# A change to a kernel

A Trainium2 kernel in Tile. Each change is traced through the code before it is run; then its result is given, and at the end why.

## The inputs

From the reference program:

~~~python
D_MODEL = 1024
BATCH = 1
SEQ = 256
DEPTH = 1
N_META = 16
HEAD_DIM = 64
ATTN_HEADS = (D_MODEL // 2) // HEAD_DIM
KV_HEADS = 2
GQA_GROUP = ATTN_HEADS // KV_HEADS
ATTN_WIDTH = ATTN_HEADS * HEAD_DIM
KV_WIDTH = KV_HEADS * HEAD_DIM
LRU_WIDTH = D_MODEL // 2
LRU_BLOCKS = 8
LRU_BLOCK = LRU_WIDTH // LRU_BLOCKS
LRU_C = 8.0
CONV_WIDTH = 4
WINDOW = 128
BLOCK = 128
PAD = BLOCK - N_META
MIX_WIDTH = ATTN_WIDTH + LRU_WIDTH
IN_WIDTH = ATTN_WIDTH + 2 * KV_WIDTH + 2 * LRU_WIDTH
D_FF = 4 * D_MODEL
EPS = 1e-6
NEG = -1e30
HEAD_DIM_2 = 128
N_HEADS_MOBA = 8
N_HEADS_GDN = 8
MOBA_WIDTH = N_HEADS_MOBA * HEAD_DIM_2
GDN_WIDTH = N_HEADS_GDN * HEAD_DIM_2
MOBA_BLOCK = 256
MOBA_TOPK = 3
MOBA_Q_CHUNK = 32
GDN_CHUNK = 64
ROPE_THETA = 10000.0
D_FF_2 = -(-8 * D_MODEL // (3 * 256)) * 256
PLE_DIM = 256
IN_SIZES = (MOBA_WIDTH, MOBA_WIDTH, MOBA_WIDTH, 3 * GDN_WIDTH, GDN_WIDTH,
            N_HEADS_GDN, N_HEADS_GDN, D_MODEL, D_MODEL)
IN_WIDTH_2 = int(sum(IN_SIZES))
def setup_inputs(seed=0):
    out = dict(first_inputs(seed))
    for name, value in second_inputs(seed + 1).items():
        if name != "x":
            out[name + "_2"] = value
    return out
def setup_inputs(seed=0):
    import zlib
    import numpy as np
    out = dict(_drawn_inputs(seed))
    spreads = {}
    factors = {'b_a': 30.738, 'b_x': 8.0, 'attn_sinks': 8.0}
    for name, (base, spread) in spreads.items():
        noise = np.random.default_rng([zlib.crc32(name.encode()), seed]).standard_normal(out[name].shape)
        drawn = base * np.exp(spread * noise) if base else spread * noise
        out[name] = __import__('jax').numpy.asarray(drawn.astype(out[name].dtype))
    for name, factor in factors.items():
        out[name] = (out[name] * factor).astype(out[name].dtype)
    return out
~~~

## The kernel

This version passes the check below. Parts that the changes do not touch are left out, as marked.

~~~python
from contextlib import ExitStack
import numpy as np
import concourse.bass as bass
from concourse import mybir
from concourse._compat import with_exitstack
F32 = mybir.dt.float32
F32R = mybir.dt.float32r
BF16 = mybir.dt.bfloat16
AF = mybir.ActivationFunctionType
ALU = mybir.AluOpType
AX = mybir.AxisListType
PSUM = bass.MemoryType.PSUM
P = 128
D = 1024
KD = D // P
T = 256
NM = 16
GW = 544
TM = T + NM
EPS = 1e-6
NEG = -1e30
NW, NR, NG = 9, 4, 36
TAILS = [5, 5, 5, 5]
HOP, AHEAD, SLACK, LEAD, URGENT = 0.2, 1.2, 0.0, 1.6, 2
ADD, SUB, MUL, MAX = ALU.add, ALU.subtract, ALU.mult, ALU.max
CST = {}
# ... lines 27 to 31 left out
NCST = _off
VEC = {}
_off = 0
for _n, _w in (("conv_w", 16), ("conv_b", 4), ("b_a", 4), ("b_x", 4), ("lam", 4), ("conv2", 96), ("gdn", 1)):
    VEC[_n] = (_off, _w)
    _off += _w
NVEC = _off
ROWS = {"g_pre_mix": 0, "g_post_mix": 1, "g_pre_ffn": 2, "g_post_ffn": 3, "ln_pre_mix": 4,
        "ln_post_mix": 5, "ln_pre_ffn": 6, "ln_post_ffn": 7, "ln_ple": 8}
WARM = 30
DHI, DCP = 0.0, 1.0
FIRST = "x0 x1 x2 x3 k0 k1 q0 q1 y0 y1"
MIXED = "01234567"
ORDER = "0 ga 1 2 3 pa z gb"
SAME = dict(act=0.1, dve=0.12, pool=0.1, pe=0.0, dma=0.0)
class Clock:
    def __init__(self):
        self.now = dict.fromkeys(("act", "dve", "pool", "pe", "dma"), 0.0)
        self.done, self.read, self.by = {}, {}, {}
        self.bank, self.user = {}, {}
    def of(self, *tiles):
        return max((self.done.get(t.tensor.name, 0.0) for t in tiles), default=0.0)
# ... lines 54 to 72 left out
def parts_of(x):
    n = x.tensor.name
    if not n.startswith("uT"):
        return [n]
    dims = [d[1] for d in x.ap[1:]]
    (k, c), m = divmod(x.offset, TM), dims[0] if len(dims) > 1 else 1
    return [f"{n}.{i}.{j}" for i in range(k // 4, (k + m - 1) // 4 + 1) for j in range(c // P, (c + dims[-1] - 1) // P + 1)]
class Timed:
    def __init__(self, clock, eng, name):
        self.clock, self.eng, self.name = clock, eng, name
# ... lines 83 to 117 left out
def griffin_then_moba_gdn_kernel(ctx: ExitStack, tc, a, out):
    nc = tc.nc
    clk = Clock()
    act, dve, pool, pe, dma = (Timed(clk, e, n) for e, n in (
        (nc.scalar, "act"), (nc.vector, "dve"), (nc.gpsimd, "pool"), (nc.tensor, "pe"), (nc.sync, "dma")))
    cp = ctx.enter_context(tc.tile_pool(name="cp", bufs=1))
    wp = ctx.enter_context(tc.tile_pool(name="wp", bufs=NW))
    hp = ctx.enter_context(tc.tile_pool(name="hp", bufs=1))
    pp = ctx.enter_context(tc.tile_pool(name="pp", bufs=8, space=PSUM))
    dp = ctx.enter_context(tc.tile_pool(name="dp", bufs=1, space=bass.MemoryType.DRAM))
    ctx.enter_context(tc.manual_schedule())
    def pt():
        t = pp.tile([P, 512], F32, tag="ps", name="ps")
        clk.bank[t.tensor.name] = 0.0
        return t
    def gt(n=512, dt=F32, nm="g"):
        return hp.tile([P, GW], dt, tag="g", name=nm, bufs=NG)[:, :n]
    def gr(nm="gr"):
        return [gt(dt=F32R, nm=nm) for _ in range(2)]
    def small(nm, shape, bufs=1):
        return hp.tile(list(shape), F32, tag=nm, name=nm, bufs=bufs)
    def a3(ap, n):
        return ap.rearrange("p (a b) -> p a b", a=n)
    def bc4(ap, n=4):
        return ap.unsqueeze(1).to_broadcast([P, n, ap.shape[1]])
    def bcr(ap, n, w=P):
        return ap.unsqueeze(2).to_broadcast([P, n, w])
    def blk(j):
        return slice(j * P, (j + 1) * P)
    def sub(tiles, k):
        if isinstance(tiles, list) and (k // 2 >= len(tiles) or tiles[k // 2] is None):
            return None
        return [x[:, (k % 2) * T:(k % 2 + 1) * T] for x in tiles[k // 2]]
    def mm(o, l, r, start=True, stop=True):
        pe.matmul(o, lhsT=l, rhs=r, start=start, stop=stop)
    def mm3(o, l, r, start, stop):
        mm(o, l[0], r[0], start, False)
        mm(o, l[0], r[1], False, False)
        mm(o, l[1], r[0], False, stop)
    def start_of(eng, src):
        return max(clk.now[eng], clk.of(src))
    def copy(dst, src):
        on_dve = start_of("dve", src) + (DCP if src.tensor.name in clk.bank else DHI)
        if on_dve < start_of("act", src):
            dve.tensor_copy(dst, src)
        else:
            act.activation(dst, src, AF.Copy)
    def hilo(src, hi, lo, eng=None):
        copy(hi, src)
        (eng or dve).tensor_tensor(lo, src, hi.bitcast(F32), op=SUB)
    def tr4(src):
        ps = pt()
        for j in range(4):
            pe.transpose(ps[:, blk(j)], src[:, blk(j)], ident)
        return ps
    ident = cp.tile([P, P], F32, name="ident")
    cst = cp.tile([P, NCST], F32, name="cst")
    vec = cp.tile([P, NVEC], F32, name="vec")
    bcv = cp.tile([P, 24], F32, name="bcv")
    mhalf = cp.tile([P, 8], F32, name="mhalf")
    ones = cp.tile([P, 1], F32, name="ones")
    def C(n, i=0, w=None):
        o, full = CST[n]
        return cst[:, o + i:o + i + (full if w is None else w)]
    def V(n, i, w=1):
        o, _ = VEC[n]
        return vec[:, o + i:o + i + w]
    jobs, posts, sides = [], [], []
    END = object()
    pos = dict(dma=0, prep=0, base=0, use=0, free=0)
    flat, raws, wts, half, extras, lows = [], {}, {}, [], {}, []
    def job(srcs, fn):
        jobs.append((srcs, fn))
    def weight_dma():
        i = pos["dma"]
        if i < len(flat):
            raws[i] = wp.tile([P, D], F32, tag="raw", name="raw", bufs=NR)
            clk.now["dma"] = max([clk.now["dma"]] + lows[i - NR:i - NR + 1] * (i >= NR))
            dma.dma_start(raws[i], flat[i])
            pos["dma"] += 1
            if i in extras:
                extras[i]()
    def split(i, j, src, hi, lo):
        hilo(src, hi, lo, pool if i < 2 and (i, j) != (0, 1) else dve)
    def prep():
        i = pos["prep"]
        if not half:
            assert i < pos["free"] + NW
            while pos["dma"] <= i:
                weight_dma()
            half[:] = [wp.tile([P, D], F32R, tag=n, name=n) for n in ("whi", "wlo")]
            split(i, 0, *[x[:, 0:512] for x in [raws[i]] + half])
            return
        split(i, 1, *[x[:, 512:D] for x in [raws.pop(i)] + half])
        lows.append(clk.of(half[1]))
        wts[i] = tuple(half)
        half.clear()
        pos["prep"] += 1
        while pos["dma"] < min(len(flat), pos["prep"] + NR):
            weight_dma()
    def arrival():
        return clk.of(raws[pos["prep"]]) if pos["prep"] in raws else 1e9
    def prefetch():
        while pos["prep"] < min(len(flat), pos["free"] + NW) and (
                pos["prep"] < pos["use"] + URGENT or
                max(clk.now["act"], clk.now["dve"], arrival()) < clk.now["pe"] + AHEAD):
            prep()
    def weight(j):
        i = pos["base"] + j
        pos["use"] = max(pos["use"], i + 1)
        while pos["prep"] <= i:
            prep()
        return wts[i]
    def free(j):
        pos["free"] = pos["base"] + j
        for i in [i for i in wts if i < pos["free"]]:
            del wts[i]
    def advance(s):
        y = next(s[1], END)
        if y is END:
            sides.remove(s)
        else:
            s[0] = () if y is None else y if isinstance(y, (tuple, list)) else (y,)
        return y is not END and y is not None
    def side(g, first=False):
        s = [(), g]
        sides.insert(0 if first else len(sides), s)
        advance(s)
    def tick(weights=True):
        for fn in posts[:]:
            posts.remove(fn)
            fn()
        for s in sides[:]:
            while s in sides and clk.of(*s[0]) + HOP <= clk.now["pe"] + (LEAD if isinstance(s[0], Soon) else SLACK):
                if not advance(s):
                    break
        if weights:
            prefetch()
    def idle():
        for fn in posts[:]:
            posts.remove(fn)
            fn()
        for s in [s for s in sides if not s[0]]:
            advance(s)
        todo = [s for s in sides if s[0]]
        if todo:
            s = min(todo, key=lambda s: clk.of(*s[0]))
            clk.now["pe"] = max(clk.now["pe"], clk.of(*s[0]) + HOP)
            advance(s)
        prefetch()
    def run():
        for srcs, _ in jobs:
            flat.extend(srcs)
        for srcs, fn in jobs:
            if pos["base"]:
                tick()
            fn()
            free(len(srcs))
            pos["base"] += len(srcs)
        while posts or sides:
            idle()
    def kview(w, n):
        return [[x[:, i * (D // n):(i + 1) * (D // n)] for i in range(n)] for x in w]
    def gain(n, scale=None, eng=dma):
        t = [gt(nm="gain") for _ in range(2)]
        for j in range(2):
            eng.dma_start(t[j], a["rows"][ROWS[n], j * 512:(j + 1) * 512].partition_broadcast(P))
            if scale is not None:
                pool.tensor_scalar(t[j], t[j], scale, None, op0=MUL)
        return t
    def pow_mhalf(dst, ss, scale, eps, eng):
        r, c = ss.shape
        ms = small("ms", (P, 8), 8)
        eng.tensor_scalar(ms[:r, :c], ss, scale, eps, op0=MUL, op1=ADD)
        pool.tensor_tensor(dst, ms[:r, :c], mhalf[:r, :c], op=ALU.pow)
    def sq_half(ss, j, src):
        r = src.shape[0]
        junk = hp.tile([P, 512], BF16, tag="junk", name="junk", bufs=2)
        act.activation(junk[:r], src, AF.Square, scale=1.0 / 32, accum_out=ss[:r, j:j + 1])
    def rstd(ss, r, eps):
        ms = small("ms", (P, 8), 8)
        dve.scalar_tensor_tensor(ms[:r, 0:1], in0=ss[:r, 0:1], scalar=eps, in1=ss[:r, 1:2], op0=ADD, op1=ADD)
        pool.tensor_tensor(ms[:r, 1:2], ms[:r, 0:1], mhalf[:r, 0:1], op=ALU.pow)
        return ms[:r, 1:2]
    def norm_of(hv, eps=EPS):
        ss = small("ss", (P, 2), 8)
        for j in range(2):
            sq_half(ss, j, hv[j])
        return rstd(ss, hv[0].shape[0], eps)
    def now(g):
        for _ in g:
            pass
    def u_T(us, dst, col):
        r = us[0].shape[0]
        for j in range(2):
            yield us[j]
            ps = a3(pt(), 4)
            for k in range(4):
                pe.transpose(ps[:, k, :r], us[j][:, blk(k)], ident[:r, :r])
            hilo(ps[:, :, :r], dst[0][:, 4 * j:4 * j + 4, col:col + r], dst[1][:, 4 * j:4 * j + 4, col:col + r])
    def uT_tiles():
        return [hp.tile([P, KD, TM], F32R, tag=f"uT{i}", name=f"uT{i}") for i in range(2)]
    def ws_pair(src, rhs, post):
        st = {}
        def fn(m):
            if m == 0:
                st["ps"] = pt()
            w = kview(weight(0), KD)
            for k in range(KD):
                mm3(st["ps"][:, m * T:(m + 1) * T], [x[k] for x in w], when(lambda: rhs(k)), k == 0, k == KD - 1)
                if k % 2:
                    tick()
            if m == 1:
                posts.append(lambda: post(st["ps"]))
        for m in range(2):
            job([src[m]], lambda m=m: fn(m))
    def ws_one(src, rhs, n, post):
        def fn():
            ps = pt()
            w = kview(weight(0), KD)
            for k in range(KD):
                mm3(ps[:, :n], [x[k] for x in w], rhs()(k), k == 0, k == KD - 1)
                if k % 2:
                    tick()
            posts.append(lambda: post(ps))
        job([src], fn)
    def tok_mm(ps, t, kk, w, u, cols=slice(0, 512)):
        w = kview(w, 2)
        for k in range(2):
            mm3(ps[t][:, 0:cols.stop - cols.start], [x[:, 2 * kk + k, blk(t)] for x in u], [x[k][:, cols] for x in w],
                kk == 0 and k == 0, kk == 3 and k == 1)
            tick()
    def tok_split(groups, after=None, cut=()):
# ... lines 351 to 353 left out
            def part(g, t, ks):
                u = U.get("next") or U["u"]
                for kk in ks:
                    c = 0
                    for x, n in zip(ps[g][t], widths[g]):
                        cols = slice(c, c + n)
                        tok_mm({t: x}, t, kk, weight(4 * g + kk), u, cols)
                        if kk == 3:
                            posts.append(lambda x=x, cols=cols: groups[g][1]({t: x}, t, *([cols] if cut else [])))
                        c += n
# ... lines 364 to 379 left out
    def when(u):
        while u() is None:
            idle()
        return u()
    def ko1(acc, w, u, j, t, first, last):
        mm3(acc[t][j], [x[:, blk(t)] for x in u], [x[j] for x in w], first, last)
    def ko(acc, src, u, first):
        def fn():
            if first:
                acc[:] = [[pt(), pt()] for t in range(2)]
            w = kview(weight(0), 2)
            for t in range(2):
                for j in range(2):
                    ko1(acc, w, when(u), j, t, first, False)
                    tick()
        job([src], fn)
    ready = {}
    tails = list(TAILS)
    def ko_tail(acc, srcs, us, chain):
# ... lines 399 to 412 left out
        job(list(srcs), fn)
    def chain_norm(g1, hv, eps, g2, dst, raw_T=False):
        def chain(acc, t, fin):
            ss = small("ss", (P, 2), 8)
# ... lines 417 to 424 left out
            yield Soon([ss])
            rs = rstd(ss, P, eps)
            yield Soon([rs])
            s2 = small("ss", (P, 2), 8)
            for j in range(2):
                dve.scalar_tensor_tensor(hv[t][j], in0=m[j], scalar=rs, in1=hv[t][j], op0=MUL, op1=ADD)
                if not raw_T:
                    sq_half(s2, j, hv[t][j])
            us = hv[t]
            if not raw_T:
                yield Soon([s2])
                rs = rstd(s2, P, EPS)
                us = []
                yield Soon([rs])
                for j in range(2):
                    us.append(gt(nm="u"))
                    dve.scalar_tensor_tensor(us[j], in0=hv[t][j], scalar=rs, in1=g2[j], op0=MUL, op1=MUL)
            yield from u_T(us, dst(), t * P)
            ready[t] = True
        return chain
    def softplus(dst, src, n):
        e = small("sp_e", (P, 16))[:, :n]
        act.activation(e, src, AF.Abs)
        act.activation(e, e, AF.Exp, scale=-1.0)
        s = small("sp_s", (P, 16))[:, :n]
        dve.tensor_scalar(s, e, 2.0, None, op0=ADD)
        dve.reciprocal(s, s)
        pool.tensor_tensor(s, s, e, op=MUL)
        s2 = small("sp_s2", (P, 16))[:, :n]
        pool.tensor_tensor(s2, s, s, op=MUL)
        p = small("sp_p", (P, 16))[:, :n]
        pool.tensor_scalar(p, s2, 2.0 / 19, None, op0=MUL)
        for c in (17, 15, 13, 11, 9, 7, 5, 3, 1):
            pool.tensor_scalar(p, p, 2.0 / c, None, op0=ADD)
            pool.tensor_tensor(p, p, s if c == 1 else s2, op=MUL)
        pool.tensor_scalar(s, src, 0.0, None, op0=MAX)
        pool.tensor_tensor(dst, s, p, op=ADD)
    def softmax4(parts, scale, sink, norm):
        mx = small("s_m", (P, 4), 4)
        sm = small("s_r", (P, 8), 4)
        for i, (s, src, mask, red) in enumerate(parts):
            dve.scalar_tensor_tensor(s, in0=src, scalar=scale, in1=mask, op0=MUL, op1=ADD)
            for x, (c0, c1) in red:
                dve.tensor_reduce(mx[:, c0:c1], x, axis=AX.X, op=MAX)
        if sink is not None:
            dve.tensor_tensor(a3(mx, 2), a3(mx, 2), sink, op=MAX)
        dve.tensor_scalar(mx, mx, -1.0, None, op0=MUL)
        yield mx
        for k, x in enumerate(norm):
            act.activation(x, x, AF.Exp, bias=mx[:, k:k + 1], accum_out=sm[:, k:k + 1])
        if sink is not None:
            dve.tensor_tensor(a3(mx, 2), a3(mx, 2), sink, op=ADD)
            act.activation(sm[:, 4:8], mx, AF.Exp)
        yield sm
        if sink is not None:
            dve.tensor_tensor(sm[:, 0:4], sm[:, 0:4], sm[:, 4:8], op=ADD)
        dve.reciprocal(sm[:, 0:4], sm[:, 0:4])
        for k, x in enumerate(norm):
            dve.tensor_scalar(x, x, sm[:, k:k + 1], None, op0=MUL)
        yield norm
    hh = [hp.tile([P, D], F32, name=f"h{t}") for t in range(2)]
    h = [[x[:, 0:512], x[:, 512:1024]] for x in hh]
    e_d = dp.tile([P, 2048], F32, name="e_d")
    praw = gt()
    wab = [gt() for i in range(2)]
    U = {}
    G = {}
    xmt = wp.tile([P, D], F32, tag="whi", name="xmt")
    xm = [xmt[:NM, j * 512:(j + 1) * 512] for j in range(2)]
    warm = gt(P, nm="warm")
    gc = small("gc", (P, KD))
    xT = [gt(GW, nm="xT") for _ in range(4)]
    dve.memset(warm, 1.0)
    dve.memset(mhalf, -0.5)
    dve.memset(ones, 1.0)
    hb, nl, spl, c4 = (small(n, (P, w)) for n, w in (("hb", 8), ("nl", 4), ("spl", 4), ("c4", 8)))
    def lru_consts():
        dve.tensor_scalar(hb, V("b_a", 0, 8), 0.5, None, op0=MUL)
        dve.tensor_scalar(nl, V("lam", 0, 4), -1.0, None, op0=MUL)
        softplus(spl, nl, 4)
        pool.tensor_scalar(c4[:, 0:4], spl, -4.0, None, op0=MUL)
        pool.tensor_scalar(c4[:, 4:8], spl, 4.0, None, op0=MUL)
    def vec_dma():
        dma.dma_start(vec, a["vec"])
    def attn_dma():
        dma.dma_start(bcv, a["bc"].partition_broadcast(P))
        dma.dma_start(cst[:, :400], a["cst"][:, :400])
    def cst_dma():
        dma.dma_start(cst[:, 400:], a["cst"][:, 400:])
    extras.update({4: lambda: dma.dma_start(wab[0], a["wab"][0]), 5: lambda: dma.dma_start(wab[1], a["wab"][1]),
                   7: attn_dma, 6: lambda: dma.dma_start(praw, a["pT"]), 20: cst_dma})
    pT = []
    S1 = dict(q=[], kv=[], mix=[None] * 8, att={}, lru=[], conv=[])
    def start():
        u = U["u"] = uT_tiles()
        def x_dma(i):
            dma.dma_start(xT[i], a["xT"][:, i * GW:(i + 1) * GW])
        def x_prep(k):
            x, g = xT[k // 2][:, (k % 2) * TM:(k % 2 + 1) * TM], gc[:, k:k + 1]
            act.activation(u[0][:, k, :], x, AF.Copy, scale=g)
            dve.scalar_tensor_tensor(u[1][:, k, :], in0=x, scalar=g, in1=u[0][:, k, :].bitcast(F32), op0=MUL, op1=SUB)
        act.dma_start(gc, a["gc"])
        x_dma(0)
        weight_dma()
        for i in (1, 2, 3):
            x_dma(i)
        weight_dma()
        dma.dma_start(xmt[:NM], a["meta"])
        dma.dma_start(ident, a["ident"])
        dma.dma_start(hh[0], a["x"][0:P, :])
        weight_dma()
        dma.dma_start(hh[1], a["x"][P:T, :])
        vec_dma()
        weight_dma()
        ps = pt()
        for _ in range(WARM):
            mm(ps[:, 0:P], warm, warm)
        x_prep(0)
        x_prep(1)
        prep()
        x_prep(2)
        x_prep(3)
        prep()
        for k in range(4, 8):
            x_prep(k)
        side(rms())
    def rms():
        dg = gt(TM, nm="dg")
        rows = ((xm, 0, NM), (h[0], NM, P), (h[1], NM + P, P))
        sq = []
        for hv, c, r in rows:
            yield hv
            sq.append(small("ss", (P, 2), 8))
            for j in range(2):
                sq_half(sq[-1], j, hv[j])
            yield sq[-1], ident
            rs = rstd(sq[-1], r, EPS)
            dve.tensor_scalar(dg[:r, c:c + r], ident[:r, :r], rs, None, op0=MUL)
        yield dg
        ps = pt()
        for c, r in ((NM, P), (NM + P, P), (0, NM)):
            mm(ps[:, c:c + r], warm[:r, :], dg[:r, c:c + r])
        rB = gt(TM, nm="rB")
        copy(rB, ps[:, :TM])
        S1["rB"] = rB
        yield vec
        lru_consts()
        yield praw
        pT[:] = gr()
        hilo(praw, *pT)
    job([], start)
    def scaled_by(ps, n, go):
        def g_():
            while "rB" not in S1:
                yield
            yield S1["rB"]
            x = gt(n)
            if n == TM:
                dve.tensor_tensor(x, ps[:, :TM], S1["rB"], op=MUL)
            else:
                dve.tensor_tensor(a3(x, 2), a3(ps, 2), S1["rB"][:, NM:].unsqueeze(1).to_broadcast([P, 2, T]), op=MUL)
            go(x)
        side(g_())
    def ple():
        accs = [[pt(), pt()] for t in range(2)]
# ... lines 590 to 595 left out
        def spill():
            for t in range(2):
                for j in range(2):
                    yield accs[t][j]
                    ev = gt(nm="ev")
                    copy(ev, accs[t][j])
                    k = 2 * t + j
                    dma.dma_start(e_d[:, k * 512:(k + 1) * 512], ev)
        side(spill())
    w1 = a["w1in"]
    def uc(c0, n):
        return lambda k: [x[:, k, c0:c0 + n] for x in U["u"]]
    def kv_post(c, ps):
        def go(t):
            S1["kv"].append(t)
            if c == 1:
                side(v_tok(t))
        scaled_by(ps, TM, go)
    def v_tok(vT):
        yield vT
        ps = pt()
        pe.transpose(ps[:NM, 0:P], vT[:, 0:NM], ident)
        for t in range(2):
            pe.transpose(ps[:, blk(1 + t)], vT[:, NM + t * P:NM + (t + 1) * P], ident)
        vtok = S1["vtok"] = a3(gt(3 * P), 3)
        dve.tensor_copy(vtok[:NM, 0, :], ps[:NM, 0:P])
        dve.tensor_copy(vtok[:, 1:3, :], a3(ps[:, P:3 * P], 2))
    def attn(j):
        qt, kT = S1["q"][j], S1["kv"][0]
        yield qt, kT
        pss = [pt(), pt()]
        for t in range(2):
            for b in range(2):
                r = slice(64 * b, 64 * b + 64)
                c, c0 = (slice(0, 144), 0) if t == 0 else (slice(144, 400), NM)
                mm(pss[b][:, c], qt[r, blk(t)], kT[r, c0:c0 + c.stop - c.start])
        sink = bcv[:, j:j + 5:4].unsqueeze(2).to_broadcast([P, 2, 2])
        s = [gt(400), gt(400)]
        pr = [s[b][:, c] for b in range(2) for c in (slice(0, 144), slice(144, 400))]
        yield from softmax4([(s[b], pss[b][:, 0:400], C("mask_a", 0, 400),
                              [(pr[2 * b + t], (2 * b + t, 2 * b + t + 1)) for t in range(2)]) for b in range(2)],
                            0.125, sink, pr)
        ps = [pt(), pt()]
        pT_ = [gt(), gt()]
        for b in range(2):
            p0, p1 = pr[2 * b:2 * b + 2]
            pe.transpose(ps[0][:, blk(b)], p0[:, NM:144], ident)
            pe.transpose(ps[0][:NM, blk(2 + b)], p0[:, 0:NM], ident)
            for kt in range(2):
                pe.transpose(ps[1][:, blk(2 * b + kt)], p1[:, blk(kt)], ident)
        copy(pT_[0][:, 0:T], ps[0][:, 0:T])
        copy(pT_[0][:NM, T:], ps[0][:NM, T:])
        copy(pT_[1], ps[1])
        while "vtok" not in S1:
            yield
        vtok = S1["vtok"]
        yield [vtok] + pT_
        po = pt()
        for b in range(2):
            r = slice(64 * b, 64 * b + 64)
            def pv(i, k, n=P):
                return pT_[i][:n, blk(k)]
            mm(po[r, 0:P], vtok[:NM, 0, r], pv(0, 2 + b, NM), True, False)
            mm(po[r, 0:P], vtok[:, 1, r], pv(0, b), False, True)
            mm(po[r, P:T], vtok[:, 1, r], pv(1, 2 * b), True, False)
            mm(po[r, P:T], vtok[:, 2, r], pv(1, 2 * b + 1), False, True)
        if j // 2 not in S1["att"]:
            S1["att"][j // 2] = gr("mixT")
        S1["mix"][j] = sub(S1["att"], j)
        hilo(po[:, :T], *S1["mix"][j])
    def q_post(c, ps):
        def go(x):
            S1["q"] += [x[:, 0:T], x[:, T:2 * T]]
            for m in range(2):
                side(attn(2 * c + m))
        scaled_by(ps, 2 * T, go)
    def xr_post(j, ps):
        c, m = divmod(j, 2)
        if m == 0:
            S1["lru"].append(dict(xc=gt(GW), at=gt(GW), m2=gt(GW), th=[gt(GW), gt(GW)]))
        L = S1["lru"][c]
        cols = slice(m * TM, (m + 1) * TM)
        x = L["xc"][:, cols]
        def go(xr):
            act.activation(x, xr, AF.Identity, scale=V("conv_w", 12 + j), bias=V("conv_b", j))
            for s in (1, 2, 3):
                dve.scalar_tensor_tensor(x[:, s:], in0=xr[:, :TM - s], scalar=V("conv_w", 4 * (3 - s) + j),
                                         in1=x[:, s:], op0=MUL, op1=ADD)
            side(lru_gates(L, j, cols))
        scaled_by(ps, TM, go)
    def lru_gates(L, j, cols):
        yield L["xc"]
        pg = []
        for i in range(2):
            pg.append(pt())
            mm(pg[i][:, :TM], wab[i][:, blk(j)], L["xc"][:, cols])
        for i in range(2):
            act.activation(L["th"][i][:, cols], pg[i][:, :TM], AF.Tanh, scale=0.5, bias=hb[:, 4 * i + j:4 * i + j + 1])
        act.activation(L["at"][:, cols], L["th"][0][:, cols], AF.Exp, scale=c4[:, j:j + 1], bias=c4[:, j:j + 1])
        act.activation(L["th"][0][:, cols], L["th"][0][:, cols], AF.Tanh, scale=c4[:, 4 + j:5 + j],
                       bias=c4[:, 4 + j:5 + j])
        if j % 2 == 0:
            return
        yield L["at"], L["th"][0], L["th"][1]
        pool.tensor_tensor(L["m2"], L["at"], L["at"], op=MUL)
        dve.scalar_tensor_tensor(L["xc"], in0=L["th"][1], scalar=1.0, in1=L["xc"], op0=ADD, op1=MUL)
        yield L["m2"]
        dve.scalar_tensor_tensor(L["m2"], in0=L["m2"], scalar=1.0, in1=L["th"][0], op0=ADD, op1=MUL)
        if j == 1:
            return
        yield [X["m2"] for X in S1["lru"]]
        for X in S1["lru"]:
            act.activation(X["m2"], X["m2"], AF.Sqrt, scale=0.0625)
        yield [X["m2"] for X in S1["lru"]]
        for X in S1["lru"]:
            pool.tensor_tensor(X["xc"], X["xc"], X["m2"], op=MUL)
            for m in range(2):
                c = slice(m * TM, (m + 1) * TM)
                dve.tensor_tensor_scan(X["m2"][:, c], X["at"][:, c], X["xc"][:, c], 0.0, op0=MUL, op1=ADD)
            X["done"] = True
    def yr_post(c, ps):
        def go(y):
            y2 = gt()
            act.activation(y2, y, AF.Square)
            side(rec(c, y, y2))
        scaled_by(ps, 2 * T, go)
    def rec(c, y, y2):
        yield y2
        dve.tensor_scalar(y2, y2, 0.044715, 1.0, op0=MUL, op1=ADD)
        pool.tensor_tensor(y2, y2, y, op=MUL)
        yield y2
        act.activation(y2, y2, AF.Tanh, scale=float(np.sqrt(2.0 / np.pi)))
        yield y2
        dve.scalar_tensor_tensor(y, in0=y2, scalar=1.0, in1=y, op0=ADD, op1=MUL)
        while "done" not in S1["lru"][c]:
            yield
        yield S1["lru"][c]["m2"]
        pool.tensor_tensor(a3(y, 2), a3(y, 2), a3(S1["lru"][c]["m2"], 2)[:, :, NM:], op=MUL)
        yield y
        t = gr("mixT")
        hilo(y, *t)
        for m in range(2):
            S1["mix"][4 + 2 * c + m] = [x[:, m * T:(m + 1) * T] for x in t]
    for part in FIRST.split():
        c = int(part[1])
        if part[0] == "x":
            ws_one(w1[c], lambda: uc(0, TM), TM, lambda ps, c=c: xr_post(c, ps))
        elif part[0] == "k":
            ws_one(w1[4 + c], lambda: uc(0, TM), TM, lambda ps, c=c: kv_post(c, ps))
        elif part[0] == "q":
            ws_pair(w1[6 + 2 * c:8 + 2 * c], uc(NM, T), lambda ps, c=c: q_post(c, ps))
        else:
            ws_pair(w1[10 + 2 * c:12 + 2 * c], uc(NM, T), lambda ps, c=c: yr_post(c, ps))
    job([a["wple"][0], a["wple"][1]], ple)
    def new_u():
        if "next" not in U:
            U["next"] = uT_tiles()
        return U["next"]
    def boundary_chain(eps):
        g1, g2 = [None, None], [None, None]
        return g1, g2, chain_norm(g1, h, eps, g2, new_u)
    def kouter(src, us, chain, load):
        acc = []
        n = len(us)
        tail = tails.pop(0)
        for c in range(n - tail):
            ko(acc, src[c], us[c], c == 0)
            if c == 0:
                posts_at(load)
        ko_tail(acc, [src[c] for c in range(n - tail, n)], us[n - tail:], chain)
    def posts_at(fn):
        srcs, body = jobs[-1]
        def wrapped():
            posts.append(fn)
            body()
        jobs[-1] = (srcs, wrapped)
    def load_gains(pairs_):
        def load():
            for dst, n in pairs_:
                dst[:] = gain(n)
        return load
# ... lines 777 to 779 left out
    def hm4(t, r, hms):
        ps = tr4(r)
        for c in range(2):
            hilo(a3(ps[:, c * T:(c + 1) * T], 2), *[a3(x, 2)[:, :, blk(t)] for x in hms[c]])
# ... lines 784 to 787 left out
        def u_of(k):
            return lambda: sub(hms, k)
# ... lines 790 to 804 left out
    def hm_of(r, c, hms):
        t = gr("hm")
        hilo(r, *t)
        hms[c] = t
    def first1(hms):
        def post(ps, t):
            if t == 0:
                hms[0], hms[1] = gr("hm"), gr("hm")
            x = gt()
            act.activation(x, ps[t], AF.Relu)
            dve.tensor_tensor(x, x, x, op=MUL)
            def g_():
                yield x
                hm4(t, x, hms)
            side(g_())
        tok_split([(a["ff1t"][0], post)])
    def up1(c, hms):
        def post(ps):
            r = gt()
            act.activation(r, ps, AF.Relu)
            dve.tensor_tensor(r, r, r, op=MUL)
            hm_of(r, c, hms)
        ws_pair(a["ff1"][2 * c:2 * c + 2], uc(0, T), post)
# ... lines 828 to 830 left out
    glr = [hp.tile([P, 2, 8], F32R, name=f"glr{i}") for i in range(2)]
    mgt = hp.tile([P, P], F32R, name="mgt")
    neg, ea, hgn = small("neg", (P, 8)), small("ea", (P, 8)), small("hgn", (P, 1))
    def f2(ap):
        return ap.rearrange("p a b -> p (a b)")
# ... lines 836 to 871 left out
    def rope(ps, dst):
        dve.tensor_tensor(a3(dst[:, :512], 2), a3(ps, 2), C("cos").unsqueeze(1).to_broadcast([P, 2, T]), op=MUL)
        tmp = gt()
        for i in (64, 0):
            dve.tensor_tensor(a3(tmp[64 - i:P - i], 2), a3(ps[i:i + 64], 2),
                              C("sin")[i:i + 64].unsqueeze(1).to_broadcast([64, 2, T]), op=MUL)
        pool.tensor_tensor(dst, dst, tmp, op=ADD)
# ... lines 879 to 909 left out
    def v_post(i):
        def post(ps, t):
            x = gt()
            copy(x, ps[t])
            S2["v"][i].append(x)
        return post
    def qk_post(p, n):
        def post(ps):
            x = gt()
            rope(ps, x)
            S2["qk"][p].append(x)
            if n == "k":
                side(moba2(S2["qk"][p], S2["v"][p // 2], p % 2, S2["ya"]))
        return post
# ... lines 924 to 927 left out
    def tanh_post(lst):
        def post(ps):
            t = gt()
            act.activation(t, ps, AF.Tanh, scale=0.5)
            lst.append(t)
        return post
    def pa_post(c):
        def post(ps):
            dve.scalar_tensor_tensor(S2["ma"][c], in0=S2["ma"][c], scalar=1.0, in1=ps, op0=ADD, op1=MUL)
        return post
    def z_post(ps):
        th = gt()
        act.activation(th, ps, AF.Tanh, scale=0.5)
        dve.scalar_tensor_tensor(th, in0=th, scalar=1.0, in1=ps, op0=ADD, op1=MUL)
        S2["gz"].append(th)
    def pb_post(c):
        def post(ps):
            tg = S2["tgb"][c]
            dve.scalar_tensor_tensor(tg, in0=tg, scalar=1.0, in1=ps, op0=ADD, op1=MUL)
            pool.tensor_tensor(tg, tg, S2["ma"][c], op=ADD)
            def g_():
                yield tg
                t = gr("mgT")
                hilo(tg, *t)
                S2["mg"].append(t)
            side(g_())
        return post
    def qkv_post(p, q):
        def post(ps):
            f = S2["f"][p] or dict(heads=(2 * p, 2 * p + 1))
            S2["f"][p] = f
            xc = gt()
            col = [4 * (q * 8 + h) + 3 for h in f["heads"]]
            for m in range(2):
                act.activation(xc[:, m * T:(m + 1) * T], ps[:, m * T:(m + 1) * T], AF.Copy, scale=V("conv2", col[m]))
            for s in (1, 2, 3):
                for m in range(2):
                    o = m * T
                    dve.scalar_tensor_tensor(xc[:, o + s:o + T], in0=ps[:, o:o + T - s],
                                             scalar=V("conv2", col[m] - s), in1=xc[:, o + s:o + T],
                                             op0=MUL, op1=ADD)
            th = gt()
            def g_():
                yield xc
                act.activation(th, xc, AF.Tanh, scale=0.5)
                yield th
                dve.scalar_tensor_tensor(xc, in0=th, scalar=1.0, in1=xc, op0=ADD, op1=MUL)
                f["qkv"[q] + "2"] = xc
                if q == 0:
                    gm = gr("gm")
                    h0 = f["heads"][0]
                    for i in range(2):
                        c = glr[i][:, :, h0:h0 + 2].rearrange("p t h -> p h t").unsqueeze(3)
                        pool.tensor_tensor(gm[i].rearrange("p (h t n) -> p h t n", h=2, t=2),
                                           c.to_broadcast([P, 2, 2, P]),
                                           C("mle").unsqueeze(1).unsqueeze(1).to_broadcast([P, 2, 2, P]), op=MUL)
                    yield gm
                    pd = pt()
                    for i in range(2):
                        mm(pd, mgt, gm[i], i == 0, i == 1)
                    f["dec"] = gt()
                    act.activation(f["dec"], pd, AF.Exp)
                if q == 2:
                    side(gdn(f, p))
            side(g_())
        return post
    def halves(x, half):
        return x.rearrange("p (j b e c) -> p j b e c", j=4, e=2, c=half)
    def chunked(x, half, j):
        if half == 32:
            return x[:, 0:T].rearrange("p (h b j c) -> p h j b c", h=2, b=2, j=2)[:, j // 2, j % 2]
        return packed(x, half)[:, j]
    def packed(x, half):
        return x[:, 0:T].rearrange("p (j b c) -> p j b c", j=4, c=half)
    def flat_rows(sc):
        return sc.rearrange("(j b) (r c) -> (b r) j c", j=4, r=16)
    def sums4(ps, dst):
        junk = hp.tile([P, 512], BF16, tag="junk", name="junk", bufs=2)
        for j in range(4):
            act.activation(junk[:, blk(j)], ps[:, blk(j)], AF.Square, accum_out=dst[:, j:j + 1])
    def gdn(f, p):
        heads, q2, k2, v2 = f["heads"], f["q2"], f["k2"], f["v2"]
        dec = f.pop("dec")
        h2 = slice(heads[0], heads[0] + 2)
        yield k2
        sk, sq, rk, bk, nk, aq = (small(n, (P, 4), 4) for n in ("sk", "sq", "rk", "bk", "nk", "aq"))
        kt = tr4(k2)
        sums4(kt, sk)
        ks = gt()
        dve.tensor_tensor(a3(ks[:, 0:T], 2), a3(kt, 4)[:, 0::2, :], bcr(es[:, 0, h2], 2), op=MUL)
        yield sk, dec
        dve.tensor_scalar(sk, sk, 4e-6, None, op0=ADD)
# ... lines 1020 to 1024 left out
        dve.tensor_tensor(atT, pg, dec, op=MUL)
        pool.tensor_tensor(a3(atT, 4), a3(atT, 4), bc4(C("mle")), op=MUL)
        yield rk
        dve.tensor_tensor(bk, rk, rk, op=MUL)
# ... lines 1029 to 1031 left out
        A = gt()
# ... lines 1033 to 1038 left out
        sc = [dp.tile([32, T], F32, name=f"sc{p}{i}") for i in range(2)]
        X = gt()
# ... lines 1041 to 1050 left out
        dve.tensor_tensor(a3(vb, 4), a3(ps, 4), bcr(nk, 4), op=MUL)
# ... lines 1052 to 1066 left out
        M = gt()
# ... lines 1068 to 1073 left out
        Z, X = gt(), gt()
        dve.tensor_tensor(Z.rearrange("p (j b c) -> p j b c", j=4, b=8), cmp.unsqueeze(2).to_broadcast([P, 4, 8, 16]),
                          C("bd").rearrange("p (b c) -> p b c", b=8).unsqueeze(1).to_broadcast([P, 4, 8, 16]), op=MUL)
        for lv in range(3):
# ... lines 1078 to 1090 left out
            Q = gt()
# ... lines 1092 to 1129 left out
        S = ks[:, T:2 * T]
# ... lines 1131 to 1137 left out
        R = gt()
# ... lines 1139 to 1174 left out
    def pairs_of(src, rhs, post, cs=range(4)):
        for c in cs:
            ws_pair(src[2 * c:2 * c + 2], rhs, post(c))
    def qkv_jobs(p):
        for q in range(3):
            ws_pair(a["w2qkv"][6 * p + 2 * q:6 * p + 2 * q + 2], uc(0, T), qkv_post(p, q))
# ... lines 1181 to 1199 left out
        def post_g(ps, t):
            x = gt()
            act.activation(x, ps[t], AF.Tanh, scale=0.5)
            dve.scalar_tensor_tensor(x, in0=x, scalar=1.0, in1=ps[t], op0=ADD, op1=MUL)
            st[t] = x
        def post_u(ps, t):
            if t == 0:
                hms[0], hms[1] = gr("hm"), gr("hm")
            dve.tensor_tensor(st[t], st[t], ps[t], op=MUL)
            def g_():
                yield st[t]
                hm4(t, st[t], hms)
            side(g_())
        tok_split([(a["ffgt"][0], post_g), (a["ffut"][0], post_u)])
    def up2(c, hms):
        st = {}
        def post_g(ps):
            r = st["r"] = gt()
            act.activation(r, ps, AF.Tanh, scale=0.5)
            dve.scalar_tensor_tensor(r, in0=r, scalar=1.0, in1=ps, op0=ADD, op1=MUL)
        def post_u(ps):
            r = st["r"]
            dve.tensor_tensor(r, r, ps, op=MUL)
            hm_of(r, c, hms)
        ws_pair(a["ffg"][2 * c:2 * c + 2], uc(0, T), post_g)
        ws_pair(a["ffu"][2 * c:2 * c + 2], uc(0, T), post_u)
    g1 = [None, None]
    E = []
# ... lines 1228 to 1230 left out
        def g_():
            for t in range(2):
                ev = [gt(nm="e") for j in range(2)]
                for j in range(2):
                    k = 2 * t + j
                    dma.dma_start(ev[j], e_d[:, k * 512:(k + 1) * 512])
                yield ev
                rs = norm_of(ev)
                yield rs
                for j in range(2):
                    dve.scalar_tensor_tensor(ev[j], in0=ev[j], scalar=rs, in1=g[j], op0=MUL, op1=MUL)
                E.append(ev)
        side(g_())
    ffn(11, first2, up2, a["ffdown"], chain_norm(g1, h, 4 * EPS, None, new_u, True), load_e)
    def fin(j):
        def post(ps, t, c):
            r = gt()[:, c]
            act.activation(r, ps[t][:, 0:c.stop - c.start], AF.Tanh, scale=0.5)
            dve.scalar_tensor_tensor(r, in0=r, scalar=1.0, in1=E[t][j][:, c], op0=ADD, op1=MUL)
            (dve if t else pool).tensor_tensor(r, r, h[t][j][:, c], op=ADD)
            dma.dma_start(out[blk(t), j * 512 + c.start:j * 512 + c.stop], r)
        return post
    tok_split([(a["wpg"][j], fin(j)) for j in range(2)], cut=([512], [256, 256]))
    run()
def _ws(w):
    k, n = w.shape
    return np.ascontiguousarray(
        w.reshape(k // P, P, n // P, P).transpose(2, 1, 0, 3)).reshape(n // P, P, k)
def _ko(w):
    return np.ascontiguousarray(w.reshape(w.shape[0] // P, P, w.shape[1]))
def _tok(w):
    k, n = w.shape
    return np.ascontiguousarray(
        w.reshape(4, 2, P, n // 512, 512).transpose(3, 0, 2, 1, 4)).reshape(n // 512, 4, P, 1024)
# ... lines 1265 to 1283 left out
    return np.ascontiguousarray(np.concatenate([c[n] for n in CST], axis=1).astype(np.float32))
# ... lines 1285 to 1321 left out
    def cols(v, n):
        return v.reshape(-1, n, P).transpose(2, 0, 1).reshape(P, -1)
# ... lines 1324 to 1333 left out
def kernel(**inputs):
# ... lines 1335 to 1339 left out
    for name, arr in layout(inputs).items():
        arrays["in_" + name] = arr
        aps[name] = nc.dram_tensor("in_" + name, arr.shape, F32, kind="ExternalInput").ap()
    out = nc.dram_tensor("out_0", (T, D), F32, kind="ExternalOutput").ap()
# ... lines 1344 to 1348 left out
~~~

## The check

Each version is built for the chip and then run in the instruction-level simulator with its race detector on. The run must end, and the outputs must be finite and agree with the reference within bounds. A version can fail by a data race, a semaphore race, a deadlock, NaN or inf, wrong values, a read of memory that it has not written, or a refusal by the build. The simulator fills memory that was never written with NaN and refuses most reads of bytes that still belong to an earlier tile. Tile gives a tile its slot at its first write; tiles of one tag take their slots in the order in which the code first writes them, while other ready work may be reordered; a deadlock over slots is found when the kernel is built. The race detector takes semaphore waits and drains, with what follows from them, as order. Queue order serves between TensorE's matmuls and transposes, except in the row-tile case below; on another engine it does not order a compute instruction's write after an earlier compute instruction's read, whatever the distance. It also counts as data races, when nothing orders them, two engines on one PSUM bank and 32-partition quadrant, reads included; two matmuls from different row tiles of one tiling mode into one bank and quadrant; and two Pool instructions in which different Q7 cores both read or both write the same 16 partitions, the cores being counted from each operand's start partition. A wait on an engine's compute instruction covers its earlier compute instructions. Most reads of SBUF or PSUM bytes last written under another tensor's name are refused, padding included.

## Change 1, to the kernel above

~~~diff
--- before.py
+++ after.py
@@ -38,7 +38,7 @@
 NVEC = _off
 ROWS = {"g_pre_mix": 0, "g_post_mix": 1, "g_pre_ffn": 2, "g_post_ffn": 3, "ln_pre_mix": 4,
         "ln_post_mix": 5, "ln_pre_ffn": 6, "ln_post_ffn": 7, "ln_ple": 8}
-WARM = 30
+WARM = 18
 DHI, DCP = 0.0, 1.0
 FIRST = "x0 x1 x2 x3 k0 k1 q0 q1 y0 y1"
 MIXED = "01234567"
@@ -185,6 +185,7 @@
     jobs, posts, sides = [], [], []
     END = object()
     pos = dict(dma=0, prep=0, base=0, use=0, free=0)
+    also = []
     flat, raws, wts, half, extras, lows = [], {}, {}, [], {}, []
     def job(srcs, fn):
         jobs.append((srcs, fn))
@@ -193,12 +194,17 @@
         if i < len(flat):
             raws[i] = wp.tile([P, D], F32, tag="raw", name="raw", bufs=NR)
             clk.now["dma"] = max([clk.now["dma"]] + lows[i - NR:i - NR + 1] * (i >= NR))
-            dma.dma_start(raws[i], flat[i])
+            if i:
+                dma.dma_start(raws[i], flat[i])
+            else:
+                dma.dma_start(raws[i][:, 0:512], flat[i][:, 0:512])
+                also[0]()
+                dma.dma_start(raws[i][:, 512:D], flat[i][:, 512:D])
             pos["dma"] += 1
             if i in extras:
                 extras[i]()
     def split(i, j, src, hi, lo):
-        hilo(src, hi, lo, pool if i < 2 and (i, j) != (0, 1) else dve)
+        hilo(src, hi, lo)
     def prep():
         i = pos["prep"]
         if not half:
@@ -465,22 +471,21 @@
         for i, (s, src, mask, red) in enumerate(parts):
             dve.scalar_tensor_tensor(s, in0=src, scalar=scale, in1=mask, op0=MUL, op1=ADD)
             for x, (c0, c1) in red:
-                dve.tensor_reduce(mx[:, c0:c1], x, axis=AX.X, op=MAX)
+                dve.tensor_reduce(mx[:, c0:c1], x, axis=AX.X, op=MAX, negate=True)
         if sink is not None:
-            dve.tensor_tensor(a3(mx, 2), a3(mx, 2), sink, op=MAX)
-        dve.tensor_scalar(mx, mx, -1.0, None, op0=MUL)
+            dve.tensor_tensor(a3(mx, 2), a3(mx, 2), sink[1], op=ALU.min)
         yield mx
         for k, x in enumerate(norm):
             act.activation(x, x, AF.Exp, bias=mx[:, k:k + 1], accum_out=sm[:, k:k + 1])
         if sink is not None:
-            dve.tensor_tensor(a3(mx, 2), a3(mx, 2), sink, op=ADD)
+            dve.tensor_tensor(a3(mx, 2), a3(mx, 2), sink[0], op=ADD)
             act.activation(sm[:, 4:8], mx, AF.Exp)
         yield sm
         if sink is not None:
             dve.tensor_tensor(sm[:, 0:4], sm[:, 0:4], sm[:, 4:8], op=ADD)
         dve.reciprocal(sm[:, 0:4], sm[:, 0:4])
         for k, x in enumerate(norm):
-            dve.tensor_scalar(x, x, sm[:, k:k + 1], None, op0=MUL)
+            act.activation(x, x, AF.Copy, scale=sm[:, k:k + 1])
         yield norm
     hh = [hp.tile([P, D], F32, name=f"h{t}") for t in range(2)]
     h = [[x[:, 0:512], x[:, 512:1024]] for x in hh]
@@ -519,6 +524,7 @@
         u = U["u"] = uT_tiles()
         def x_dma(i):
             dma.dma_start(xT[i], a["xT"][:, i * GW:(i + 1) * GW])
+        also[:] = [lambda: x_dma(1)]
         def x_prep(k):
             x, g = xT[k // 2][:, (k % 2) * TM:(k % 2 + 1) * TM], gc[:, k:k + 1]
             act.activation(u[0][:, k, :], x, AF.Copy, scale=g)
@@ -526,7 +532,7 @@
         act.dma_start(gc, a["gc"])
         x_dma(0)
         weight_dma()
-        for i in (1, 2, 3):
+        for i in (2, 3):
             x_dma(i)
         weight_dma()
         dma.dma_start(xmt[:NM], a["meta"])
@@ -540,26 +546,27 @@
         for _ in range(WARM):
             mm(ps[:, 0:P], warm, warm)
         x_prep(0)
+        prep()
         x_prep(1)
-        prep()
-        x_prep(2)
-        x_prep(3)
-        prep()
-        for k in range(4, 8):
-            x_prep(k)
-        side(rms())
-    def rms():
         dg = gt(TM, nm="dg")
-        rows = ((xm, 0, NM), (h[0], NM, P), (h[1], NM + P, P))
-        sq = []
-        for hv, c, r in rows:
-            yield hv
-            sq.append(small("ss", (P, 2), 8))
-            for j in range(2):
-                sq_half(sq[-1], j, hv[j])
-            yield sq[-1], ident
-            rs = rstd(sq[-1], r, EPS)
-            dve.tensor_scalar(dg[:r, c:c + r], ident[:r, :r], rs, None, op0=MUL)
+        def rest():
+            for k in range(2, KD):
+                yield gc
+                x_prep(k)
+        def stats():
+            for hv, c, r in ((h[0], NM, P), (h[1], NM + P, P), (xm, 0, NM)):
+                ss = small("ss", (P, 2), 8)
+                for j in range(2):
+                    yield hv[j]
+                    sq_half(ss, j, hv[j])
+                yield ss
+                rs = rstd(ss, r, EPS)
+                yield rs
+                dve.tensor_scalar(dg[:r, c:c + r], ident[:r, :r], rs, None, op0=MUL)
+            side(rms(dg))
+        side(rest())
+        side(stats())
+    def rms(dg):
         yield dg
         ps = pt()
         for c, r in ((NM, P), (NM + P, P), (0, NM)):
@@ -620,16 +627,19 @@
         vtok = S1["vtok"] = a3(gt(3 * P), 3)
         dve.tensor_copy(vtok[:NM, 0, :], ps[:NM, 0:P])
         dve.tensor_copy(vtok[:, 1:3, :], a3(ps[:, P:3 * P], 2))
+    nsink = small("nsink", (P, 8))
     def attn(j):
         qt, kT = S1["q"][j], S1["kv"][0]
         yield qt, kT
+        if j == 0:
+            dve.tensor_scalar(nsink, bcv[:, 0:8], -1.0, None, op0=MUL)
         pss = [pt(), pt()]
         for t in range(2):
             for b in range(2):
                 r = slice(64 * b, 64 * b + 64)
                 c, c0 = (slice(0, 144), 0) if t == 0 else (slice(144, 400), NM)
                 mm(pss[b][:, c], qt[r, blk(t)], kT[r, c0:c0 + c.stop - c.start])
-        sink = bcv[:, j:j + 5:4].unsqueeze(2).to_broadcast([P, 2, 2])
+        sink = [x[:, j:j + 5:4].unsqueeze(2).to_broadcast([P, 2, 2]) for x in (bcv, nsink)]
         s = [gt(400), gt(400)]
         pr = [s[b][:, c] for b in range(2) for c in (slice(0, 144), slice(144, 400))]
         yield from softmax4([(s[b], pss[b][:, 0:400], C("mask_a", 0, 400),
@@ -705,7 +715,7 @@
             return
         yield [X["m2"] for X in S1["lru"]]
         for X in S1["lru"]:
-            act.activation(X["m2"], X["m2"], AF.Sqrt, scale=0.0625)
+            act.activation(X["m2"], X["m2"], AF.Sqrt, scale=0.25)
         yield [X["m2"] for X in S1["lru"]]
         for X in S1["lru"]:
             pool.tensor_tensor(X["xc"], X["xc"], X["m2"], op=MUL)
@@ -715,18 +725,10 @@
             X["done"] = True
     def yr_post(c, ps):
         def go(y):
-            y2 = gt()
-            act.activation(y2, y, AF.Square)
-            side(rec(c, y, y2))
+            act.activation(y, y, AF.Gelu_apprx_tanh)
+            side(rec(c, y))
         scaled_by(ps, 2 * T, go)
-    def rec(c, y, y2):
-        yield y2
-        dve.tensor_scalar(y2, y2, 0.044715, 1.0, op0=MUL, op1=ADD)
-        pool.tensor_tensor(y2, y2, y, op=MUL)
-        yield y2
-        act.activation(y2, y2, AF.Tanh, scale=float(np.sqrt(2.0 / np.pi)))
-        yield y2
-        dve.scalar_tensor_tensor(y, in0=y2, scalar=1.0, in1=y, op0=ADD, op1=MUL)
+    def rec(c, y):
         while "done" not in S1["lru"][c]:
             yield
         yield S1["lru"][c]["m2"]
@@ -968,11 +970,6 @@
                                              op0=MUL, op1=ADD)
             th = gt()
             def g_():
-                yield xc
-                act.activation(th, xc, AF.Tanh, scale=0.5)
-                yield th
-                dve.scalar_tensor_tensor(xc, in0=th, scalar=1.0, in1=xc, op0=ADD, op1=MUL)
-                f["qkv"[q] + "2"] = xc
                 if q == 0:
                     gm = gr("gm")
                     h0 = f["heads"][0]
@@ -981,6 +978,12 @@
                         pool.tensor_tensor(gm[i].rearrange("p (h t n) -> p h t n", h=2, t=2),
                                            c.to_broadcast([P, 2, 2, P]),
                                            C("mle").unsqueeze(1).unsqueeze(1).to_broadcast([P, 2, 2, P]), op=MUL)
+                yield xc
+                act.activation(th, xc, AF.Tanh, scale=0.5)
+                yield th
+                dve.scalar_tensor_tensor(xc, in0=th, scalar=1.0, in1=xc, op0=ADD, op1=MUL)
+                f["qkv"[q] + "2"] = xc
+                if q == 0:
                     yield gm
                     pd = pt()
                     for i in range(2):
~~~

### Trace

**Step 1. The hunks, in order.**
- `WARM` 30 to 18: fewer warm matmuls into one bank.
- `also`, and `weight_dma` in two halves for i = 0 with an x load between them; `raw` tag.
- `split` drops Pool; DVE now forms every low part.
- `softmax4`: negated maxima in `mx`, `ALU.min`, `sink` becomes a pair, and the normalising multiply moves to ScalarE.
- `start`: `x_dma(1)` moves; one `prep()` instead of two; `x_prep(2..7)` goes to the side `rest`; the statistics go to the side `stats`, with `dg` made earlier.
- `attn`: a new tile `nsink`, written in `attn(0)`.
- LRU square-root scale 0.0625 to 0.25; the hand-made gelu becomes `AF.Gelu_apprx_tanh`, and `y2` disappears.
- `qkv_post`: the `gm` products come before `yield xc`.

**Step 2. WARM.** `ps[:, 0:P]` is written only with `start=True`, and nobody reads it. 18 writes leave the same state as 30. Closed.

**Step 3. Is `also[0]` set when `weight_dma` first runs?** `run` extends `flat`, then the first job is `start`. There `also[:] = [lambda: x_dma(1)]` precedes the first `weight_dma()`. The order on the queue is x0, raw0 columns 0:512, x1, raw0 columns 512:1024, then `for i in (2, 3)`. All four `xT` tiles are loaded once, and 512 + 512 = D columns. For i = 1 and above the branch is the old one. Both halves write one tile, so a later `raws.pop(0)` reads only written bytes. Closed.

**Step 4. `split`.** `hilo(src, hi, lo)` has `eng` None, giving `(eng or dve)`. DVE subtraction with fp32 views in SBUF is what weights from 2 on already used, and its operands are full 128-partition tiles. Legal.

**Step 5. Does one `prep()` in `start` suffice?** It makes `half` and splits columns 0:512 of weight 0. `pos["prep"]` stays 0. In the first `ws_one`, `weight(0)` runs `while pos["prep"] <= i: prep()`; `half` is non-empty, so the second branch splits 512:D and sets `wts[0]`. Then `return wts[i]`. Closed by that loop.

**Step 6. Can a matmul be emitted before `x_prep(k)`?** This is the dangerous place: Tile can only depend on writes already traced, and `ws_one` does not use `when`.
- `side(rest())` advances to `yield gc` before `x_prep(2)`.
- `if pos["base"]: tick()` is false, as base is 0 for the first weight job.
- k = 0 and k = 1 read chunks 0 and 1, written in `start`.
- After k = 1 comes `tick()`. Its test is `clk.of(gc) + 0.2 <= pe.now + 0`. The PE clock has just passed matmuls which need chunks 0 and 1; those need ScalarE copies of [128, 272] that read `gc`, then a DVE subtraction. The Trainium skill gives about 186 ns + 0.833 ns per element plus 93 ns for a pointer operand of an ACTIVATE, about 0.5 us here. So `pe.now` exceeds gc + 0.2.
- The `while` goes on: every later yield is again `gc`, so k = 2..7 are all emitted in this one tick, before the k = 2 matmul.

`Timed.__getattr__` is left out; this uses only that an engine's clock does not run ahead of its operands. `AF.Copy` with a pointer scale was already used. The question closes on the `while` in `tick`.

**Step 7. `stats` and `dg`.** Rows are h[0] (columns 16:144), h[1] (144:272), xm (0:16). Each writes `dg[:r, c:c + r]`, and `rms` reads exactly those rectangles. `ident` is no longer awaited in a yield, but its DMA is traced in `start` earlier than the DVE read, so Tile supplies the wait. `rms(dg)` is spawned only after the third diagonal is written. The `ss` tag has eight buffers, three being used here. Closed for reads.

**Step 8. Does reading `xm` last block a slot?** `xmt` holds one of nine `whi` slots, first written by DMA. Weights 0..7 take the other eight, and weight 8 needs a slot freed by `xmt` or by an earlier weight. Weight 8 cannot be prepared ahead unless `arrival()` is below `pe.now + 1.2` or it is within URGENT of use. The `xm` and `hh` loads are queued before weight 3. Five weight loads of 512 KiB lie between, and `stats` advances as soon as PE time passes each item, so `xm` is read well before. The exact times are not shown; it looks comfortable.

**Step 9. PSUM until rB.** Each early product waits in a bank for `S1["rB"]`. x0..x3, k0, k1 would take six, plus one for rms, in eight; the warm bank has no later user. The statistics depend on loads ahead of weight 3, so rB should come within the first few jobs. No ninth bank is seen.

**Step 10. The softmax arithmetic.** `mx` = -max(x); min with -sink gives -max(max, sink). That is the previous `mx` after its multiply by -1. The exponent bias is unchanged. Next `mx + sink[0]` is sink - max, as before. For `sink` None the negated maximum alone serves as bias. Is `negate=True` a parameter that negates the result? The Trainium skill does not say; the name and its use agree. `moba2` is left out, so its call cannot be checked, though the signature is unchanged. `act.activation(x, x, AF.Copy, scale=sm[:, k:k+1])` has a [P, 1] fp32 pointer in SBUF, a legal form; Tile orders it behind the reciprocal.

**Step 11. Who writes `nsink` before attn(1) reads it?** Only `attn(0)` does, after `yield qt, kT`. `q_post` spawns attn(0) and attn(1) consecutively with slices of the same tensor, so `clk.of` is equal; list order puts attn(0) first in `tick`, and `min` in `idle` takes the first of equals. attn(2) and later use a q tensor scaled later on DVE. Thus `dve.tensor_scalar(nsink, bcv[:, 0:8], ...)` is traced first. Indices `j:j + 5:4` for j = 0..3 cover columns 0..7, within 8. `bcv` is loaded with weight 7, the second weight of q0, ahead of q0's post. Space grows by 32 bytes of data per partition.

**Step 12. The factors.** Before: gate 2·sigmoid, gelu times 2, square root times 0.25, product 1. Now gelu times 1, square root of 0.25 is 0.5, gate 2: product 1. Both `m2` scales come from one line. The old polynomial is the tanh gelu, which the new function names. `rec` keeps the `done` loop and `yield S1["lru"][c]["m2"]`; ScalarE's in-place write of `y` is tracked for Pool's read.

**Step 13. Early `gm`.** The products now run when the side is first advanced, in the post. They read `glr` and `C("mle")`. `glr` comes from `gdn_gates`, left out, as is its place in the job order; whether it is traced by then cannot be settled here. `mle` comes by `cst_dma` at weight 20, long past in the second block. `yield gm` still stands before the `mgt` matmuls, and `dec` is assigned no later than before, so `f.pop("dec")` finds it. Two `g` slots are held longer out of 36, against one `y2` per y job removed in the first block.

**Step 14. Weighing.** No printed line gives a fault. The riskiest new access is the read of u chunks 2..7 in the first `ws_one`, closed by the `while` in `tick` emitting all of `rest` after k = 1. Left over are `glr`'s unseen writer, slot pressure from the moved work, and `negate`. The forecast is a pass.

Verdict before the run: it passes the check (chance of passing: 75 in 100).

### Result

The version passed the check.

## Why change 1 passed

A near version read memory that it had not written, or went out of bounds:

~~~text
RuntimeError: Attempt to read data for sbuf tensor uT0_110 (id: 41) accessed memory that's uninitialized
~~~

From that version to this one:

~~~diff
--- before.py
+++ after.py
@@ -552,5 +552,5 @@
         def rest():
             for k in range(2, KD):
-                yield
+                yield gc
                 x_prep(k)
         def stats():
~~~

The place that could break is the first `ws_one`: it reads `uc(0, TM)` chunk by chunk, without `when`, while `x_prep(2)` to `x_prep(7)` now sit in the side generator `rest`. A read traced before its write finds nothing written.

What keeps it right is `yield gc`. `advance` turns that into a non-empty `s[0]`, so in `tick` the `while` condition is `clk.of(gc) + HOP <= clk.now["pe"]`. `gc` is loaded once, and the k = 0 and 1 products depend on copies scaled by it; by the `tick()` after k = 1 the condition most likely holds (clock code left out), and it keeps holding, so all six remaining preparations are traced before the k = 2 matmul.

The near version had a bare `yield`. `y` is then None, `s[0]` becomes `()`, and `advance` returns False, so `if not advance(s): break` ends the loop after one step: one chunk per tick, with ticks after k = 1, 3, 5, 7. The first advance only reaches the yield, so the tick after k = 1 prepares chunk 2 only, and k = 3 reads an unwritten chunk. The message names `uT0_110`, a `uT0` tile; the chunk is likely 3. The rule comes from code and message: a generator's write must be traced before its reader.

On a chip. No chip run of this version is shown, and a pass in the simulator leaves that open.

The trace in hindsight. The forecast was right. Step 6 decided it: it located the unguarded reads of chunks 2 to 7 and closed them on the `while` in `tick`, though it did not remark that a bare `yield` would break that loop.

The five weight loads of step 8 are weights 3 to 7, counted from `hh[1]`; `xm` and `hh[0]` are queued one weight earlier, before weight 2, which only adds room.

Steps 6, 8 and 9 rested on left-out clock code and estimated times; step 10 guessed at `negate`; step 13 left `glr` open. For this build and simulation the pass settles that `negate` is accepted, the `glr` order and the slot and bank pressure.

To carry over. When preparation moves into a generator advanced between matmuls, count how many steps one tick takes for the value it yields, and check that each write is traced before the first matmul that reads it.
